# K/V store semaphores merged across chunks, and the softmax-weight semaphore given a running base of one

A Trainium2 kernel in raw Bass, reviewed for correctness before it was run.

## The reference

~~~python
import math
import jax, jax.numpy as jnp
from jax import lax
import numpy as np
D_MODEL = 1024
BATCH = 1
SEQ = 2048
DEPTH = 1
W_A = D_MODEL // 2
CONV_A_WIDTH = 31
DIFF_HEAD_DIM = 64
N_DIFF_HEADS = 4
W_B = N_DIFF_HEADS * 2 * DIFF_HEAD_DIM
W_C = D_MODEL // 2
CONV_C_WIDTH = 3
N_BRANCH = 3
Q_BLOCK = 128
NORM_EPS = 1e-6
SUBLN_EPS = 1e-5
SPLIT_SIZES = (W_A, W_A, W_A,
               W_B, W_B, W_B, W_B,
               W_C, W_C, W_C, W_C,
               N_BRANCH * D_MODEL)
N_IN = sum(SPLIT_SIZES)
SPLIT_IDX = tuple(int(i) for i in np.cumsum(SPLIT_SIZES)[:-1])
kernel_name = "hybrid_conformer_diffattn_shortconv_gated"
def rmsnorm(x, g, eps=NORM_EPS):
    xf = x.astype(jnp.float32)
    y = xf * lax.rsqrt(jnp.mean(xf * xf, axis=-1, keepdims=True) + eps)
    return (y * g.astype(jnp.float32)).astype(x.dtype)
def layernorm(x, g, b, eps=NORM_EPS):
    xf = x.astype(jnp.float32)
    mu = jnp.mean(xf, axis=-1, keepdims=True)
    var = jnp.mean(jnp.square(xf - mu), axis=-1, keepdims=True)
    y = (xf - mu) * lax.rsqrt(var + eps)
    return (y * g.astype(jnp.float32) + b.astype(jnp.float32)).astype(x.dtype)
def causal_depthwise_conv(u, w):
    k, c = w.shape
    return lax.conv_general_dilated(
        u, w[:, None, :].astype(u.dtype), window_strides=(1,), padding=[(k - 1, 0)],
        dimension_numbers=("NWC", "WIO", "NWC"), feature_group_count=c)
def diff_attention(q, k, v, lam):
    b, s, h, _, dh = q.shape
    nb = s // Q_BLOCK
    qf = q.astype(jnp.float32) * (dh ** -0.5)
    kf = k.astype(jnp.float32)
    vf = v.astype(jnp.float32)
    q_blocks = jnp.moveaxis(qf.reshape(b, nb, Q_BLOCK, h, 2, dh), 1, 0)
    starts = jnp.arange(nb, dtype=jnp.int32) * Q_BLOCK
    kpos = jnp.arange(s, dtype=jnp.int32)
    def one_block(args):
        qb, start = args
        scores = jnp.einsum("bqhmd,bkhmd->bhmqk", qb, kf)
        qpos = start + jnp.arange(Q_BLOCK, dtype=jnp.int32)
        causal = kpos[None, :] <= qpos[:, None]
        scores = jnp.where(causal, scores, -jnp.inf)
        p = jax.nn.softmax(scores, axis=-1)
        a = p[:, :, 0] - lam * p[:, :, 1]
        return jnp.einsum("bhqk,bkhe->bqhe", a, vf)
    o = lax.map(one_block, (q_blocks, starts))
    return jnp.moveaxis(o, 0, 1).reshape(b, s, h, 2 * dh)
def setup_inputs(seed: int = 0) -> dict:
    key = jax.random.key(seed)
    ks = jax.random.split(key, 20)
    f32 = jnp.float32
    nrm = lambda k, shape, scale: jax.random.normal(k, shape, f32) * scale
    return {
        "x": jax.random.normal(ks[0], (BATCH, SEQ, D_MODEL), f32),
        "norm_g": 1.0 + nrm(ks[1], (DEPTH, D_MODEL), 0.05),
        "w_in": nrm(ks[2], (DEPTH, D_MODEL, N_IN), D_MODEL ** -0.5),
        "gate_b": nrm(ks[3], (DEPTH, N_BRANCH * D_MODEL), 0.02),
        "conv_a_w": nrm(ks[4], (DEPTH, CONV_A_WIDTH, W_A), CONV_A_WIDTH ** -0.5),
        "conv_a_b": nrm(ks[5], (DEPTH, W_A), 0.02),
        "ln_a_g": 1.0 + nrm(ks[6], (DEPTH, W_A), 0.05),
        "ln_a_b": nrm(ks[7], (DEPTH, W_A), 0.02),
        "w_a_out": nrm(ks[8], (DEPTH, W_A, D_MODEL), W_A ** -0.5),
        "lam_q1": nrm(ks[9], (DEPTH, DIFF_HEAD_DIM), 0.1),
        "lam_k1": nrm(ks[10], (DEPTH, DIFF_HEAD_DIM), 0.1),
        "lam_q2": nrm(ks[11], (DEPTH, DIFF_HEAD_DIM), 0.1),
        "lam_k2": nrm(ks[12], (DEPTH, DIFF_HEAD_DIM), 0.1),
        "subln_g": 1.0 + nrm(ks[13], (DEPTH, 2 * DIFF_HEAD_DIM), 0.05),
        "w_b_out": nrm(ks[14], (DEPTH, W_B, D_MODEL), W_B ** -0.5),
        "conv_c_w": nrm(ks[15], (DEPTH, CONV_C_WIDTH, W_C), CONV_C_WIDTH ** -0.5),
        "w_c_out": nrm(ks[16], (DEPTH, W_C, D_MODEL), W_C ** -0.5),
        "w_o": nrm(ks[17], (DEPTH, D_MODEL, D_MODEL), D_MODEL ** -0.5),
        "final_g": 1.0 + nrm(ks[18], (D_MODEL,), 0.05),
    }
def reference(x, norm_g, w_in, gate_b, conv_a_w, conv_a_b, ln_a_g, ln_a_b, w_a_out,
              lam_q1, lam_k1, lam_q2, lam_k2, subln_g, w_b_out, conv_c_w, w_c_out,
              w_o, final_g):
    b, s, _ = x.shape
    for l in range(DEPTH):
        h = rmsnorm(x, norm_g[l])
        proj = h @ w_in[l].astype(h.dtype)
        (a_val, a_gate, a_z, q, k, v, b_z,
         c_b, c_c, c_x, c_z, gates) = jnp.split(proj, SPLIT_IDX, axis=-1)
        u = a_val * jax.nn.sigmoid(a_gate)
        u = causal_depthwise_conv(u, conv_a_w[l]) + conv_a_b[l].astype(u.dtype)
        u = jax.nn.silu(layernorm(u, ln_a_g[l], ln_a_b[l]))
        y_a = (u * jax.nn.silu(a_z)) @ w_a_out[l].astype(u.dtype)
        lam_init = 0.8 - 0.6 * math.exp(-0.3 * l)
        lam = (jnp.exp(jnp.sum(lam_q1[l].astype(jnp.float32) * lam_k1[l].astype(jnp.float32)))
               - jnp.exp(jnp.sum(lam_q2[l].astype(jnp.float32) * lam_k2[l].astype(jnp.float32)))
               + lam_init)
        qh = q.reshape(b, s, N_DIFF_HEADS, 2, DIFF_HEAD_DIM)
        kh = k.reshape(b, s, N_DIFF_HEADS, 2, DIFF_HEAD_DIM)
        vh = v.reshape(b, s, N_DIFF_HEADS, 2 * DIFF_HEAD_DIM)
        o = diff_attention(qh, kh, vh, lam)
        o = rmsnorm(o, subln_g[l], SUBLN_EPS) * (1.0 - lam_init)
        o = o.reshape(b, s, W_B).astype(x.dtype)
        y_b = (o * jax.nn.silu(b_z)) @ w_b_out[l].astype(o.dtype)
        yc = c_b * causal_depthwise_conv(c_c * c_x, conv_c_w[l])
        y_c = (yc * jax.nn.silu(c_z)) @ w_c_out[l].astype(yc.dtype)
        g = jax.nn.sigmoid(gates + gate_b[l].astype(gates.dtype)).reshape(b, s, N_BRANCH, D_MODEL)
        merged = g[:, :, 0] * y_a + g[:, :, 1] * y_b + g[:, :, 2] * y_c
        x = x + merged @ w_o[l].astype(merged.dtype)
    return rmsnorm(x, final_g)
_drawn_inputs = setup_inputs
def setup_inputs(seed=0):
    import zlib
    import numpy as np
    out = dict(_drawn_inputs(seed))
    spreads = {}
    factors = {'gate_b': 8.0,
     'conv_a_b': 8.0,
     'ln_a_g': 5.205,
     'ln_a_b': 24.757,
     'lam_q1': 30.025,
     'lam_k1': 44.299,
     'lam_k2': 34.584,
     'subln_g': 4.714,
     'lam_q2': 8.0}
    for name, (base, spread) in spreads.items():
        noise = np.random.default_rng([zlib.crc32(name.encode()), seed]).standard_normal(out[name].shape)
        drawn = base * np.exp(spread * noise) if base else spread * noise
        out[name] = __import__('jax').numpy.asarray(drawn.astype(out[name].dtype))
    for name, factor in factors.items():
        out[name] = (out[name] * factor).astype(out[name].dtype)
    return out
~~~

## The kernel before

This version passed the check below.

Parts that the change does not touch are left out, as marked.

~~~python
from contextlib import ExitStack, contextmanager
import concourse.bass as bass
from concourse import mybir
import numpy as np
F32 = mybir.dt.float32
F32R = mybir.dt.float32r
BF16 = mybir.dt.bfloat16
ALU = mybir.AluOpType
ACT = mybir.ActivationFunctionType
AX = mybir.AxisListType
P = 128
D = 1024
SEQ = 2048
CHUNK = 512
NCHUNK = SEQ // CHUNK
NT = CHUNK // P
KT = D // P
H = 4
KB = 4
TAPS_A = 31
TAPS_C = 3
HALO_A = TAPS_A - 1
HALO_C = TAPS_C - 1
HEAD_TILES = 11
Q_, K_, V_, BZ, AG, AV, AZ, CC_, CX, CB, CZ = range(HEAD_TILES)
SLOTS = HEAD_TILES - V_
M_OUT = 8
OUT_W = 5
OUT_G = 6
WO_T = 8
W_HEADS = H * HEAD_TILES
W_CHUNK = W_HEADS + M_OUT * OUT_W + WO_T
G_OUT = W_HEADS
G_WO = W_HEADS + M_OUT * OUT_G
G_CHUNK = G_WO + WO_T
BANK_CHUNK = G_WO // 2 + 1
NORM_EPS = 1e-6
SUBLN_EPS = 1e-5
LAM_INIT = 0.8 - 0.6 * 1.0
MASKED = -(2.0 ** 100)
FLT_MAX = float(np.finfo(np.float32).max)
OMAX = 2.0 ** 64
OSCALE = 2.0 ** -4
QSCALE = 0.125
COL_CW = 0
COL_CB = COL_CW + H * TAPS_A
COL_LG = COL_CB + H
COL_LB = COL_LG + H
COL_CC = COL_LB + H
COL_GB = COL_CC + H * TAPS_C
COL_SG = COL_GB + 3 * M_OUT
COLS = COL_SG + 1
def units_before(c):
    return sum(16 * (k + 1) for k in range(c))
def unit(c, hp, s, t, j):
    J = c + 1
    return units_before(c) + hp * (8 * J) + (s * 4 * J + t * J + j)
def head_at(c, hp, s):
    return 4 * c + 2 * hp + s
def tile_at(c, hp, s, t):
# ... lines 61 to 75 left out
def score_slot(c, s, t, j):
    return (s * 4 * (c + 1) + t * (c + 1) + j) % 2
def score_use(c, hp, s, t, j):
    J = c + 1
    k = score_slot(c, s, t, j)
    return units_before(c) // 2 + c * (2 - k) + 4 * J * hp + (s * 4 * J + t * J + j) // 2
def turn_before(c):
    return 8 * (c + 1) + sum(4 * (1 + 4 * (k + 1)) for k in range(c))
def input_turn(i):
    c = i // 8
    return i if c == 0 else turn_before(c - 1) + 4 * (1 + 4 * c) + i - 8 * c
def input_turned(i):
    return i + 1 + 6 * (i // 8)
def turned_before(c):
    return 8 * (c + 1) + 6 * c
def v_turned(c, hp, s):
    return turned_before(c) + 2 * hp + s + 1
def head_steps(c):
    return 2 * (TAPS_A - 1 + TAPS_C + NT * (5 + 3))
OUT_STEPS = 2
def turn_v(c, hp, s):
    J = c + 1
    return turn_before(c) + 2 * (1 + 4 * J) * hp + (1 + 4 * J) * s
def turn_unit(c, hp, s, t, j):
    return turn_v(c, hp, s) + 1 + t * (c + 1) + j
def o_use(c, hp, s, t):
    return 33 * c + 16 * hp + 8 * s + 2 * t
def width(c, t, j):
    return CHUNK if j < c else (t + 1) * P
def build(nc, x, w_stream, cols, norm_g, final_g, lam_v, out, kd, vd):
    with ExitStack() as ctx:
        def sb(name, shape, dt=F32):
            return ctx.enter_context(nc.sbuf_tensor(name, shape, dt))
        def psum(name, shape):
            return ctx.enter_context(nc.psum_tensor(name, shape, F32))
        def sem(name):
            return ctx.enter_context(nc.semaphore(name))
        hT = sb("hT", [P, 2, KT, CHUNK], F32R)
        KM = sb("KM", [P, 2, SEQ], F32R)
        VM = sb("VM", [P, SEQ // P, 2 * P], F32R)
        mTh = KM[:, :, :].rearrange("p m (k n) -> p (m k) n", n=CHUNK)
        mTl = VM[:, :, :].rearrange("p (m k) n -> p m (k n)", m=M_OUT)
        PX = sb("PX", [P, 2, SEQ])
        xres = PX[:, :, :].rearrange("p m (k n) -> p (m k) n", n=D)
        A = sb("A", [P, SEQ])
        AS = A[:, :].rearrange("p (h n) -> p h n", n=CHUNK)
        ZA = sb("ZA", [P, 2, KB, CHUNK], F32R)
        QM = ZA[:, 0, :, :]
        AT = ZA[:, 1, 0:2, :].rearrange("p a (b n) -> p a b n", b=4)
        ZB = sb("ZB", [P, 2, KB, CHUNK], F32R)
        ZC = sb("ZC", [P, 2, KB, CHUNK], F32R)
        Wraw = sb("Wraw", [P, 2, D])
        Whi = sb("Whi", [P, 2, D], F32R)
        Wlo = sb("Wlo", [P, 2, D], F32R)
        xrow = sb("xrow", [P, 2, D])
# ... lines 131 to 133 left out
        UC = sb("UC", [P, H, CHUNK])
        U = sb("U", [P, HALO_A + CHUNK])
        V2 = sb("V2", [P, HALO_C + CHUNK])
        VT = V2[:, 0:CHUNK]
        ACC = sb("ACC", [P, CHUNK])
        CT = sb("CT", [P, CHUNK])
        Y = sb("Y", [P, CHUNK])
        TG = sb("TG", [P, 2, CHUNK])
        SZB = sb("SZB", [P, CHUNK])
# ... lines 143 to 151 left out
        col = sb("col", [P, COLS])
        haloA = sb("haloA", [P, H, HALO_A])
        haloC = sb("haloC", [P, H, HALO_C])
        negm = sb("negm", [P, NCHUNK, 2])
        lsum = sb("lsum", [P, NCHUNK, 2])
        wexp = sb("wexp", [P, NCHUNK, 2])
        wl = sb("wl", [P, NCHUNK, 2])
        sc = sb("sc", [P, NCHUNK, 2])
        mmin = sb("mmin", [P, 2])
        Lt = sb("Lt", [P, 2])
        Lr = sb("Lr", [P, 2])
        lamv = sb("lamv", [P, 2])
        lamt = sb("lamt", [P, 4, 64])
        lamd = sb("lamd", [P, 4])
        stat = sb("stat", [P, 6, 4])
        nhalf = sb("nhalf", [P, 4])
        lnst = sb("lnst", [P, 5, NT])
        PJ = [psum(f"PJ{b}", [P, CHUNK]) for b in range(2)]
        SC = [psum(f"SC{b}", [P, 2, CHUNK]) for b in range(2)]
        TB = psum("TB", [P, CHUNK])
        OB = psum("OB", [P, CHUNK])
        par_in = sem("par_in")
        w_in0, w_in1 = sem("w_in0"), sem("w_in1")
        w_loaded = [w_in0, w_in1]
        x_loaded = [sem("x_loaded0"), sem("x_loaded1")]
        xres_loaded = sem("xres_loaded")
        k_loaded, v_loaded = sem("k_loaded"), sem("v_loaded")
        k_stored = [sem(f"k_stored{c}") for c in range(NCHUNK - 1)]
        v_stored = [sem(f"v_stored{c}") for c in range(NCHUNK - 1)]
        out_stored = sem("out_stored")
        w_hi, w_lo = sem("w_hi"), sem("w_lo")
        group_done = sem("group_done")
        pj_free = [sem("pj_free0"), sem("pj_free1")]
        sc_free = [sem("sc_free0"), sem("sc_free1")]
        tb_free, ob_free = sem("tb_free"), sem("ob_free")
        qk_done, t_done, pv_done = sem("qk_done"), sem("t_done"), sem("pv_done")
        turned = sem("turned")
        ot_done, var_done = sem("ot_done"), sem("var_done")
        qk_hi, v_hi = sem("qk_hi"), sem("v_hi")
        tanh_done = sem("tanh_done")
        negm_ready, wdiff_ready, wexp_done = sem("negm_ready"), sem("wdiff_ready"), sem("wexp_done")
        sc_ready, half_done, comb_done = sem("sc_ready"), sem("half_done"), sem("comb_done")
        at_hi = sem("at_hi")
        osq_done, ovar_ready, opow_done, on_ready = (
            sem("osq_done"), sem("ovar_ready"), sem("opow_done"), sem("on_ready"))
        o_ready = sem("o_ready")
        zb_hi, zb_lo = sem("zb_hi"), sem("zb_lo")
        zcf_ready, zc_hi, zc_lo = sem("zcf_ready"), sem("zc_hi"), sem("zc_lo")
        conv_done = sem("conv_done")
        const_ready, const_pool = sem("const_ready"), sem("const_pool")
        lam_dot, lam_exp = sem("lam_dot"), sem("lam_exp")
        ln_d, ln_sq, ln_var, ln_pow, ln_diag, ln_n, ln_tanh, zaf_ready, za_hi, za_lo = (
            sem("ln_d"), sem("ln_sq"), sem("ln_var"), sem("ln_pow"), sem("ln_diag"), sem("ln_n"),
            sem("ln_tanh"), sem("zaf_ready"), sem("za_hi"), sem("za_lo"))
        acc_ready, mt_hi, mt_lo = sem("acc_ready"), sem("mt_hi"), sem("mt_lo")
        xsq_done, xvar_ready, xpow_done, xn_ready, h_hi = (
# ... lines 208 to 224 left out
        def _(sp):
            def load_weights(w, wrapped, slot, cols_=D):
                wait(sp, w_hi, w - 1)
                wait(sp, w_lo, w - 1)
                if isinstance(wrapped, int):
                    src = w_stream[wrapped, :, 0:cols_]
                else:
                    src = w_stream[bass.ds(wrapped, 1), :, 0:cols_].rearrange("a p n -> p (a n)")
                sp.dma_start(Wraw[:, slot, 0:cols_], src).then_inc(w_loaded[slot], 16)
            def load_x(c, t):
                if c > 0:
                    wait(sp, zaf_ready, H * c)
                if t >= 2:
                    wait(sp, turned, input_turned(2 * (NT * c + t - 2) + 1))
                sp.dma_start(xrow[:, t % 2, :], x[0, c * CHUNK + t * P:c * CHUNK + (t + 1) * P, :]
                             ).then_inc(x_loaded[t % 2], 16)
            sp.dma_start(xrow[:, 0, :], x[0, 0:P, :]).then_inc(x_loaded[0], 16)
            sp.dma_start(gfull[:, :], norm_g[0:1, :].to_broadcast([P, D])).then_inc(par_in, 16)
            sp.dma_start(xrow[:, 1, :], x[0, P:2 * P, :]).then_inc(x_loaded[1], 16)
            load_weights(0, 0, 0)
            sp.dma_start(col[:, :], cols[:, :]).then_inc(par_in, 16)
            load_weights(1, 1, 1)
            sp.dma_start(lamt[:, :, :].rearrange("p a n -> p (a n)"),
                         lam_v[0:1, :].to_broadcast([P, 256])).then_inc(par_in, 16)
            sp.dma_start(ffull[:, :], final_g[0:1, :].to_broadcast([P, D])).then_inc(par_in, 16)
            load_x(0, 2)
            load_x(0, 3)
            for c in range(NCHUNK):
                done = c * CHUNK
                if c > 0:
                    sp.wait_ge(k_stored[c - 1], 16 * H)
                    sp.wait_ge(v_stored[c - 1], 16 * H)
                for loop in head_pairs(sp, c):
                    with loop as hp:
                        for s in range(2):
                            h = 2 * hp + s
                            for idx in range(HEAD_TILES):
                                w = weight_at(c, hp, s, idx) + 2
                                load_weights(w, w - W_CHUNK * c, bank_of(s, idx))
                                if idx == 0 and c > 0:
                                    sp.wait_ge(group_done, G_CHUNK * c)
                                    sp.wait_ge(qk_done, unit(c, hp, s, 0, 0))
                                    sp.dma_start(KM[:, :, 0:done].bitcast(F32), kd[bass.ds(h, 1), :, :, 0:done].rearrange(
                                        "a p m n -> p (a m) n")).then_inc(k_loaded, 16)
                                if idx == 1 and c > 0:
                                    sp.wait_ge(pv_done, unit(c, hp, s, 0, 0))
                                    sp.dma_start(VM[:, 0:done // P, :].bitcast(F32), vd[bass.ds(h, 1), :, 0:done // P, :].rearrange(
                                        "a p b n -> p (a b) n")).then_inc(v_loaded, 16)
                                if idx == 4 and c < NCHUNK - 1:
                                    wait(sp, pj_free[bank_of(s, K_)], bank_use(c, hp, s, K_) + 1)
                                    sp.dma_start(kd[bass.ds(h, 1), :, :, done:done + CHUNK].rearrange(
                                        "a p m n -> p (a m) n"), KM[:, :, done:done + CHUNK].bitcast(F32)
                                        ).then_inc(k_stored[c], 16)
                                    sp.wait_ge(tb_free, turn_v(c, hp, s) + 1)
                                    sp.dma_start(vd[bass.ds(h, 1), :, done // P:done // P + NT, :].rearrange(
                                        "a p b n -> p (a b) n"), VM[:, done // P:done // P + NT, :].bitcast(F32)
                                        ).then_inc(v_stored[c], 16)
                for loop in out_pairs(sp):
                    with loop as mp:
                        for s in range(2):
                            for r in range(OUT_W):
                                w = out_weight(c, mp, s, r) + 2
                                load_weights(w, w - W_CHUNK * c, (OUT_W * s + r) % 2)
                for i in range(WO_T):
                    w = W_CHUNK * c + W_CHUNK - WO_T + i + 2
                    if w < W_CHUNK * NCHUNK:
                        load_weights(w, w % W_CHUNK, i % 2)
                    if i == 0:
                        sp.wait_ge(comb_done, units_before(c + 1))
                        sp.dma_start(xres, x[0, done:done + CHUNK, :].rearrange("(t p) n -> p t n", p=P)
                                     ).then_inc(xres_loaded, 16)
                    if c + 1 < NCHUNK and i < NT:
                        load_x(c + 1, i)
                for t in range(NT):
                    sp.wait_ge(row_ready, NT * c + t + 1)
                    sp.dma_start(out[0, done + t * P:done + (t + 1) * P, :], xres[:, t, :]).then_inc(out_stored, 16)
            sp.wait_ge(out_stored, 16 * NT * NCHUNK)
        @block.tensor
        def _(pe):
            def project(bank, slot, ktiles, rhs, lo=0, hi=None, off=0):
                hi = 3 * ktiles if hi is None else hi
                for n in range(lo, hi):
                    k, q = n // 3, n % 3
                    wt = (Wlo if q == 2 else Whi)[:, slot, off + k * P:off + (k + 1) * P]
# ... lines 309 to 329 left out
            def scores(c, hp, s, t, j):
                k = score_slot(c, s, t, j)
                if t == 0 and j == 0:
                    pe.wait_ge(pj_free[bank_of(s, Q_)], bank_use(c, hp, s, Q_) + 1)
                    pe.wait_ge(pj_free[bank_of(s, K_)], bank_use(c, hp, s, K_) + 1)
                    if c > 0:
                        pe.wait_ge(k_loaded, 16 * (head_at(c - 1, hp, s) + 1))
                wait(pe, sc_free[k], score_use(c, hp, s, t, j))
                w = width(c, t, j)
# ... lines 339 to 354 left out
            def times_v(c, hp, s, t, j):
                pe.wait_ge(tb_free, turn_unit(c, hp, s, t, j) + 1)
                if j == 0:
                    wait(pe, ob_free, o_use(c, hp, s, t))
                    if t == 0:
                        pe.wait_ge(tb_free, turn_v(c, hp, s) + 1)
                        if c > 0:
                            pe.wait_ge(v_loaded, 16 * (head_at(c - 1, hp, s) + 1))
                nb = width(c, t, j) // P
                for b in range(nb):
# ... lines 365 to 443 left out
            for i in range(8):
                turn_input(i)
            for c in range(NCHUNK):
                pe.wait_ge(tb_free, input_turn(8 * c + 7) + 1)
                for loop in head_pairs(pe, c):
# ... lines 449 to 483 left out
                for i in range(WO_T):
# ... lines 485 to 505 left out
                    mm.then_inc(group_done, 1)
                    if c + 1 < NCHUNK:
                        turn_input(8 * (c + 1) + i)
        def next_head_weight(eng, split, c, hp, s, idx):
# ... lines 510 to 526 left out
        def hi_part(act, w, slot, used, turn):
            act.wait_ge(w_loaded[slot], 16 * turn)
            wait(act, group_done, used)
            act.activation(Whi[:, slot, :], Wraw[:, slot, :], ACT.Copy).then_inc(w_hi, 1)
        def lo_part(pool, w, slot, used, turn):
            pool.wait_ge(w_hi, w + 1)
            wait(pool, group_done, used)
            pool.tensor_tensor(Wlo[:, slot, :], Wraw[:, slot, :], Whi[:, slot, :].bitcast(F32),
                               ALU.subtract).then_inc(w_lo, 1)
        def za_hi_part(act, c, h):
            act.wait_ge(zaf_ready, H * c + h + 1)
            act.activation(ZA[:, 0, h, :], UC[:, h, :], ACT.Copy).then_inc(za_hi, 1)
        @block.scalar
        def _(act):
            def x_square(i):
                t = i % NT
                act.wait_ge(x_loaded[t % 2], 16 * (i // 2 + 1))
                wait(act, xvar_ready, i)
                act.activation(A[:, 0:D], xrow[:, t % 2, :], ACT.Square, accum_out=stat[:, 0, 0:1]).then_inc(xsq_done, 1)
            def x_hi(i):
                act.wait_ge(turned, input_turned(i))
                t, r = (i // 2) % NT, i % 2
                act.activation(hT[:, 0, 4 * r:4 * r + 4, t * P:(t + 1) * P],
                               TB[:, :].rearrange("p (k n) -> p k n", k=4), ACT.Copy).then_inc(h_hi, 1)
            def wexp_step(c, hp, s, t):
                J = c + 1
                if J > 1:
                    n = 16 * (c - 1) + 8 * hp + 4 * s + t
                    act.wait_ge(wdiff_ready, n + 1)
                    act.activation(wexp[:, 0:J, :], wexp[:, 0:J, :], ACT.Exp).then_inc(wexp_done, 1)
            def exp_unit(c, hp, s, t, j):
                J = c + 1
                u = unit(c, hp, s, t, j)
                k = score_slot(c, s, t, j)
                act.wait_ge(negm_ready, u + 1)
                wait(act, comb_done, u - J + 1)
                w = width(c, t, j)
                for m in range(2):
                    a = act.activation(PX[:, m, j * CHUNK:j * CHUNK + w], SC[k][:, m, 0:w], ACT.Exp,
                                       bias=negm[:, j, m:m + 1], accum_out=lsum[:, j, m:m + 1])
                a.then_inc(sc_free[k], 1)
            def scale_unit(c, hp, s, t, j):
                u = unit(c, hp, s, t, j)
                if j == 0:
                    act.wait_ge(sc_ready, tile_at(c, hp, s, t) + 1)
                wait(act, t_done, u - c)
                w = width(c, t, j)
                act.activation(A[:, j * CHUNK:j * CHUNK + w], PX[:, 0, j * CHUNK:j * CHUNK + w], ACT.Copy,
                               scale=sc[:, j, 0:1]).then_inc(half_done, 1)
            def at_hi_unit(c, hp, s, t, j):
                u = unit(c, hp, s, t, j)
                act.wait_ge(t_done, u + 1)
                wait(act, pv_done, u)
                nb = width(c, t, j) // P
                act.activation(AT[:, 0, 0:nb, :], TB[:, 0:nb * P].rearrange("p (b n) -> p b n", n=P),
                               ACT.Copy).then_inc(at_hi, 1)
            def o_square(c, hp, s, t):
                n = tile_at(c, hp, s, t)
                act.wait_ge(o_ready, n + 1)
                act.activation(osq[:, :], osq[:, :], ACT.Square, scale=OSCALE,
                               accum_out=stat[:, 0, 1:2]).then_inc(osq_done, 1)
            def zb_hi_tile(c, hp, s, t):
                n = tile_at(c, hp, s, t)
                act.wait_ge(ob_free, o_use(c, hp, s, t) + 2)
                act.activation(ZB[:, 0, bass.ds(2 * hp + s, 1), t * P:(t + 1) * P], zbf[:, :], ACT.Copy).then_inc(zb_hi, 1)
            def tile_act(c, hp, s, idx):
                b = bank_of(s, idx)
                src = PJ[b]
                hd = head_at(c, hp, s)
                if idx in (Q_, K_, BZ, AG, AZ, CZ):
                    act.wait_ge(group_done, group_at(c, hp, s, idx) + 1)
                if idx == Q_:
                    wait(act, qk_done, unit(c, hp, s, 0, 0))
                    for m in range(2):
                        for half in range(2):
                            a = act.activation(QM[64 * half:64 * half + 64, m, :], src[64 * m:64 * m + 64, :],
                                               ACT.Copy, scale=QSCALE)
                    a.then_inc(qk_hi, 1)
                if idx == K_:
                    if c < NCHUNK - 1:
                        wait(act, k_stored[c], 16 * (2 * hp + s))
                    for m in range(2):
                        a = act.activation(KM[0:64, m, c * CHUNK:(c + 1) * CHUNK], src[64 * m:64 * m + 64, :], ACT.Copy)
                    a.then_inc(qk_hi, 1)
                if idx in (BZ, AG, AZ, CZ):
                    n = (BZ, AG, AZ, CZ).index(idx)
                    s0, i0 = ((s - 1, AZ), (s - 1, CZ), (s, BZ), (s, AV))[n]
                    wait(act, pj_free[bank_of(s0, i0)], bank_use(c, hp, s0, i0) + 1)
                    a = act.activation(TG[:, n % 2, :], src[:, :], ACT.Tanh, scale=0.5)
                    a.then_inc(pj_free[b] if idx == AG else tanh_done, 1)
            def v_hi_part(c, hp, s):
                hd = head_at(c, hp, s)
                act.wait_ge(turned, v_turned(c, hp, s))
                wait(act, pv_done, unit(c, hp, s, 0, 0))
                if c < NCHUNK - 1:
                    wait(act, v_stored[c], 16 * (2 * hp + s))
                act.activation(VM[:, 4 * c:4 * c + 4, 0:P], TB[:, :].rearrange("p (b n) -> p b n", n=P),
                               ACT.Copy).then_inc(v_hi, 1)
            def zc_hi_part(c, hp, s):
                hd = head_at(c, hp, s)
                act.wait_ge(zcf_ready, hd + 1)
                act.activation(ZC[:, 0, bass.ds(2 * hp + s, 1), :], CT[:, :], ACT.Copy).then_inc(zc_hi, 1)
            def head(c, hp, s):
                next_head_weight(act, hi_part, c, hp, s, Q_)
                tile_act(c, hp, s, Q_)
                next_head_weight(act, hi_part, c, hp, s, K_)
                tile_act(c, hp, s, K_)
                for n in range(SLOTS):
                    idx = V_ + n
                    t, half = n // 2, n % 2
                    qk = [(t, j) for j in (2 * half, 2 * half + 1) if j <= c and n < 8]
                    tp = [(t - 1, j) for j in (2 * half, 2 * half + 1) if j <= c and n >= 2]
                    if half == 0 and n >= 4:
                        o_square(c, hp, s, n // 2 - 2)
                    if half == 0 and n >= 2:
                        wexp_step(c, hp, s, n // 2 - 1)
                    if half == 0 and n >= 2:
                        for j in range(c + 1):
                            scale_unit(c, hp, s, n // 2 - 1, j)
                    if qk and n > 0:
                        exp_unit(c, hp, s, *qk[0])
                    if n > 0:
                        tile_act(c, hp, s, idx - 1)
# ... lines 650 to 676 left out
                dst = (TG[:, 0, :], TG[:, 1, :], SZB[:, :])[g]
                act.activation(dst, PJ[g % 2][:, :], ACT.Tanh, scale=0.5,
                               bias=col[:, bass.ds(COL_GB + g * M_OUT + m, 1)]).then_inc(pj_free[g % 2], 1)
            def r_square(c, t):
                s0, v = ((pj_free[0], BANK_CHUNK * (c + 1)), (pj_free[1], BANK_CHUNK * (c + 1)), (ob_free, 33 * (c + 1)),
                         (sc_free[0], units_before(c + 1) // 2 + 2 * (c + 1)))[t]
                act.wait_ge(s0, v)
                wait(act, rvar_ready, NT * c + t)
                act.activation(A[:, D:2 * D], xres[:, t, :], ACT.Square, accum_out=stat[:, 0, 2:3]).then_inc(rsq_done, 1)
            act.wait_ge(par_in, 64)
            act.wait_ge(lam_dot, 1)
            act.activation(lamd[:, 2:4], lamd[:, 0:2], ACT.Exp).then_inc(lam_exp, 1)
            for i in range(NT):
                x_square(i)
                if i == 0:
                    hi_part(act, 0, 0, 0, 1)
                x_hi(2 * i)
                x_hi(2 * i + 1)
            for c in range(NCHUNK):
                for loop in head_pairs(act, c):
                    with loop as hp:
                        head(c, hp, 0)
                        head(c, hp, 1)
                for b in range(2):
                    act.wait_ge(pj_free[b], BANK_CHUNK * c + W_HEADS // 2)
                act.wait_ge(ob_free, 33 * c + 32)
                if c < NCHUNK - 1:
                    act.wait_ge(k_stored[c], 16 * H)
                    act.wait_ge(v_stored[c], 16 * H)
                for loop in out_pairs(act):
                    with loop as mp:
                        peeled = isinstance(mp, int)
                        for s in range(2):
                            m = 2 * mp + s
                            for g in range(OUT_G):
                                next_out_weight(act, hi_part, c, mp, s, g)
                                if g < 3:
                                    gate(c, mp, s, g)
                                if peeled and s == 0 and g == 0:
                                    for h in range(H):
                                        act.wait_ge(ln_d, H * c + h + 1)
                                        act.activation(AS[:, h, :], UC[:, h, :], ACT.Square).then_inc(ln_sq, 1)
                                if peeled and s == 0 and g == 2:
                                    for h in range(H):
                                        act.wait_ge(ln_n, H * c + h + 1)
                                        if h >= 2:
                                            act.wait_ge(zaf_ready, H * c + h - 1)
                                        act.activation((U if h % 2 == 0 else V2)[:, 0:CHUNK], UC[:, h, :], ACT.Tanh,
                                                       scale=0.5).then_inc(ln_tanh, 1)
                                        if h >= 1:
                                            za_hi_part(act, c, h - 1)
                                    za_hi_part(act, c, H - 1)
                            act.wait_ge(acc_ready, M_OUT * c + m + 1)
                            act.activation(mTh[:, bass.ds(m, 1), :], Y[:, :], ACT.Copy, scale=0.5).then_inc(mt_hi, 1)
                for i in range(WO_T):
                    if not (c == NCHUNK - 1 and i == WO_T - 1):
                        next_final_weight(act, hi_part, c, i)
                    if c + 1 < NCHUNK:
                        if i % 2 == 0:
                            x_square(NT * (c + 1) + i // 2)
# ... lines 737 to 740 left out
        def _(pool):
# ... lines 742 to 750 left out
            def head(c, hp, s):
# ... lines 752 to 759 left out
                power(c, 1, ovar_ready, tile_at(c, hp, s, NT - 1) + 1, opow_done)
                hd = head_at(c, hp, s)
                pool.wait_ge(zc_hi, hd + 1)
                dst = bass.ds(2 * hp + s, 1)
# ... lines 764 to 778 left out
            for i in range(NT):
                power(0, 0, xvar_ready, i + 1, xpow_done)
                if i == 0:
                    lo_part(pool, 0, 0, 0, 1)
            for c in range(NCHUNK):
                for loop in head_pairs(pool, c):
                    with loop as hp:
# ... lines 786 to 801 left out
                for i in range(WO_T):
                    if not (c == NCHUNK - 1 and i == WO_T - 1):
                        next_final_weight(pool, lo_part, c, i)
                    if c + 1 < NCHUNK and i % 2 == 0:
                        power(c, 0, xvar_ready, NT * (c + 1) + i // 2 + 1, xpow_done)
                for t in range(NT):
                    power(c, 2, rvar_ready, NT * c + t + 1, rpow_done)
        @block.vector
        def _(dve):
            steps = {"base": 0, "n": 0}
            def step(ins):
                ins.then_inc(dve_step, 1)
                steps["n"] += 1
                dve.wait_ge(dve_step, steps["base"] + steps["n"])
            def clamp(k, source, scale, eps, ready):
                step(dve.tensor_scalar(stat[:, 1, k:k + 1], source, scale, eps, ALU.mult, ALU.add))
                dve.tensor_scalar(stat[:, 3, k:k + 1], stat[:, 1, k:k + 1], FLT_MAX, None, ALU.is_le)
                dve.tensor_scalar(stat[:, 2, k:k + 1], stat[:, 1, k:k + 1], FLT_MAX, None, ALU.min).then_inc(ready, 1)
            def x_scale(i):
                t = i % NT
                dve.wait_ge(xsq_done, i + 1)
                clamp(0, stat[:, 0, 0:1], 1.0 / D, NORM_EPS, xvar_ready)
                dve.wait_ge(xpow_done, i + 1)
                dve.wait_ge(xvar_ready, i + 1)
                step(dve.tensor_tensor(stat[:, 5, 0:1], stat[:, 4, 0:1], stat[:, 3, 0:1], ALU.mult))
                dve.scalar_tensor_tensor(out=xrow[:, t % 2, :], in0=xrow[:, t % 2, :], scalar=stat[:, 5, 0:1],
                                         in1=gfull[:, :], op0=ALU.mult, op1=ALU.mult).then_inc(xn_ready, 1)
            def x_lo(i):
                dve.wait_ge(h_hi, i + 1)
                t, r = (i // 2) % NT, i % 2
                dst = (slice(4 * r, 4 * r + 4), slice(t * P, (t + 1) * P))
                dve.tensor_tensor(hT[:, 1, dst[0], dst[1]], TB[:, :].rearrange("p (k n) -> p k n", k=4),
                                  hT[:, 0, dst[0], dst[1]].bitcast(F32), ALU.subtract).then_inc(tb_free, 1)
            def max_unit(c, hp, s, t, j):
                u = unit(c, hp, s, t, j)
                k = score_slot(c, s, t, j)
                if c > 0 and j == 0:
                    wait(dve, wdiff_ready, 16 * (c - 1) + 8 * hp + 4 * s + t)
                dve.wait_ge(qk_done, u + 1)
                w = width(c, t, j)
                dve.tensor_reduce(negm[:, j, :], SC[k][:, :, 0:w], AX.X, ALU.max, negate=True).then_inc(negm_ready, 1)
            def stats_a(c, hp, s, t):
                J = c + 1
                last = (c, hp, s, t, J - 1)
                for j in range(max(0, J - 2), J):
                    dve.wait_ge(sc_free[score_slot(c, s, t, j)], score_use(c, hp, s, t, j) + 1)
                if J > 1:
                    dve.wait_ge(negm_ready, unit(*last) + 1)
                    step(dve.tensor_reduce(mmin[:, :], negm[:, 0:J, :].rearrange("p j m -> p m j"), AX.X, ALU.min))
                    for m in range(2):
                        a = dve.tensor_scalar(wexp[:, 0:J, m], negm[:, 0:J, m], mmin[:, m:m + 1], -1.0,
                                              ALU.subtract, ALU.mult)
                    a.then_inc(wdiff_ready, 1)
            def stats_b(c, hp, s, t):
                J = c + 1
                total = lsum[:, 0, :]
                if J > 1:
                    dve.wait_ge(wexp_done, 16 * (c - 1) + 8 * hp + 4 * s + t + 1)
                    step(dve.tensor_tensor(wl[:, 0:J, :], wexp[:, 0:J, :], lsum[:, 0:J, :], ALU.mult))
                    step(dve.tensor_reduce(Lt[:, :], wl[:, 0:J, :].rearrange("p j m -> p m j"), AX.X, ALU.add))
                    total = Lt[:, :]
                step(dve.reciprocal(Lr[:, :], total))
                if J > 1:
                    step(dve.tensor_tensor(mmin[:, :], Lr[:, :], lamv[:, :], ALU.mult))
                    for m in range(2):
                        a = dve.tensor_scalar(sc[:, 0:J, m], wexp[:, 0:J, m], mmin[:, m:m + 1], None, ALU.mult)
                else:
                    a = dve.tensor_tensor(sc[:, 0, :], Lr[:, :], lamv[:, :], ALU.mult)
                a.then_inc(sc_ready, 1)
                dve.wait_ge(sc_ready, tile_at(c, hp, s, t) + 1)
            def combine(c, hp, s, t, j):
                u = unit(c, hp, s, t, j)
                w = width(c, t, j)
                dve.wait_ge(half_done, u + 1)
                dve.scalar_tensor_tensor(out=A[:, j * CHUNK:j * CHUNK + w], in0=PX[:, 1, j * CHUNK:j * CHUNK + w],
                                         scalar=sc[:, j, 1:2], in1=A[:, j * CHUNK:j * CHUNK + w],
                                         op0=ALU.mult, op1=ALU.add).then_inc(comb_done, 1)
            def at_lo_unit(c, hp, s, t, j):
                u = unit(c, hp, s, t, j)
                dve.wait_ge(at_hi, u + 1)
                nb = width(c, t, j) // P
                dve.tensor_tensor(AT[:, 1, 0:nb, :], TB[:, 0:nb * P].rearrange("p (b n) -> p b n", n=P),
                                  AT[:, 0, 0:nb, :].bitcast(F32), ALU.subtract).then_inc(tb_free, 1)
            def o_sum(c, hp, s, t):
                n = tile_at(c, hp, s, t)
# ... lines 887 to 923 left out
            def tile_dve(c, hp, s, idx):
                b = bank_of(s, idx)
                src = PJ[b]
                hd = head_at(c, hp, s)
                h = 2 * hp + s
                grp = group_at(c, hp, s, idx)
# ... lines 930 to 990 left out
            def v_lo_part(c, hp, s):
                hd = head_at(c, hp, s)
                dve.wait_ge(v_hi, hd + 1)
                dve.tensor_tensor(VM[:, 4 * c:4 * c + 4, P:2 * P], TB[:, :].rearrange("p (b n) -> p b n", n=P),
                                  VM[:, 4 * c:4 * c + 4, 0:P].bitcast(F32), ALU.subtract).then_inc(tb_free, 1)
            TAPS = {4: (0, 6), 5: (6, 13), 6: (13, 19), 7: (19, 26), 8: (26, TAPS_A)}
# ... lines 997 to 1014 left out
                        for j in range(c + 1):
                            combine(c, hp, s, n // 2 - 1, j)
                    if half == 0 and n >= 4:
                        o_norm(c, hp, s, n // 2 - 2)
                    if n > 0:
                        tile_dve(c, hp, s, idx - 1)
                    if n == 1:
                        v_lo_part(c, hp, s)
                    if half == 0 and n >= 4:
                        zb_tile(c, hp, s, n // 2 - 2)
                    if tp:
                        at_lo_unit(c, hp, s, *tp[0])
                    for u in qk[1:]:
                        max_unit(c, hp, s, *u)
                    for u in tp[1:]:
                        at_lo_unit(c, hp, s, *u)
                    if n in TAPS:
                        conv_taps(c, hp, s, *TAPS[n])
                for j in range(2, c + 1):
                    at_lo_unit(c, hp, s, NT - 1, j)
                o_sum(c, hp, s, NT - 1)
                tile_dve(c, hp, s, CZ)
                o_var(c, hp, s, NT - 1)
                o_norm(c, hp, s, NT - 1)
                zb_tile(c, hp, s, NT - 1)
            dve.memset(haloA[:, :, :], 0.0)
            dve.memset(haloC[:, :, :], 0.0)
            dve.memset(lamv[:, :], 1.0)
            dve.wait_ge(par_in, 64)
            for k in range(2):
                a = dve.tensor_tensor_reduce(lamt[:, 2 * k, :], lamt[:, 2 * k, :], lamt[:, 2 * k + 1, :], 1.0, 0.0,
                                             ALU.mult, ALU.add, lamd[:, k:k + 1])
            a.then_inc(lam_dot, 1)
            dve.tensor_scalar(col[:, COL_CW:COL_CB], col[:, COL_CW:COL_CB], 0.5, None, ALU.mult)
            dve.tensor_scalar(col[:, COL_GB:COL_SG], col[:, COL_GB:COL_SG], 0.5, None, ALU.mult)
            step(dve.tensor_scalar(col[:, COL_SG:COLS], col[:, COL_SG:COLS], 1.0 - LAM_INIT, 0.5, ALU.mult, ALU.mult))
            dve.wait_ge(lam_exp, 1)
            step(dve.tensor_tensor(lamd[:, 0:1], lamd[:, 2:3], lamd[:, 3:4], ALU.subtract))
            step(dve.tensor_scalar(lamv[:, 1:2], lamd[:, 0:1], LAM_INIT, -1.0, ALU.add, ALU.mult))
            for i in range(NT):
                x_scale(i)
                x_lo(2 * i)
                x_lo(2 * i + 1)
            for c in range(NCHUNK):
                for loop in head_pairs(dve, c):
                    n0 = steps["n"]
                    with loop as hp:
                        if not isinstance(hp, int):
                            steps["base"] = hp * head_steps(c)
                        head(c, hp, 0)
                        head(c, hp, 1)
                    if c > 0:
                        assert steps["n"] - n0 == head_steps(c), (c, steps["n"] - n0)
                        steps["base"] = 0
                        steps["n"] = n0 + 2 * head_steps(c)
# ... lines 1070 to 1146 left out
                for i in range(WO_T):
                    if i == 4:
                        add_half(0)
                    if c + 1 < NCHUNK:
                        if i % 2 == 0:
                            x_scale(NT * (c + 1) + i // 2)
# ... lines 1153 to 1188 left out
def kernel(**inputs):
# ... lines 1190 to 1201 left out
    args = [nc.dram_tensor(k, a.shape, F32, kind="ExternalInput").ap() for k, a in arrays.items()]
    args.append(nc.dram_tensor("out", (1, SEQ, D), F32, kind="ExternalOutput").ap())
    kd = nc.dram_tensor("keys", (H, P, 2, SEQ), F32, kind="Internal").ap()
    vd = nc.dram_tensor("values", (H, P, SEQ // P, 2 * P), F32, kind="Internal").ap()
# ... lines 1206 to 1209 left out
~~~

## The change

The per-chunk lists `k_stored` and `v_stored` become one semaphore each, counted over the whole kernel, so every wait is a running total of heads stored so far. The count on `wdiff_ready` moves into one helper, `wdiff_at`, shared by the vector and scalar engines. A start-up `memset` gives that semaphore its first increment, so the first tile of chunk 1 waits for a positive value like every other tile. No data movement or arithmetic is meant to change.

~~~diff
--- before.py
+++ after.py
@@ -99,8 +99,10 @@
 def turn_unit(c, hp, s, t, j):
     return turn_v(c, hp, s) + 1 + t * (c + 1) + j
 def o_use(c, hp, s, t):
     return 33 * c + 16 * hp + 8 * s + 2 * t
+def wdiff_at(c, hp, s, t):
+    return 16 * (c - 1) + 8 * hp + 4 * s + t + 1
 def width(c, t, j):
     return CHUNK if j < c else (t + 1) * P
 def build(nc, x, w_stream, cols, norm_g, final_g, lam_v, out, kd, vd):
     with ExitStack() as ctx:
@@ -175,10 +177,9 @@
         w_loaded = [w_in0, w_in1]
         x_loaded = [sem("x_loaded0"), sem("x_loaded1")]
         xres_loaded = sem("xres_loaded")
         k_loaded, v_loaded = sem("k_loaded"), sem("v_loaded")
-        k_stored = [sem(f"k_stored{c}") for c in range(NCHUNK - 1)]
-        v_stored = [sem(f"v_stored{c}") for c in range(NCHUNK - 1)]
+        k_stored, v_stored = sem("k_stored"), sem("v_stored")
         out_stored = sem("out_stored")
         w_hi, w_lo = sem("w_hi"), sem("w_lo")
         group_done = sem("group_done")
         pj_free = [sem("pj_free0"), sem("pj_free1")]
@@ -251,10 +252,10 @@
             load_x(0, 3)
             for c in range(NCHUNK):
                 done = c * CHUNK
                 if c > 0:
-                    sp.wait_ge(k_stored[c - 1], 16 * H)
-                    sp.wait_ge(v_stored[c - 1], 16 * H)
+                    sp.wait_ge(k_stored, 16 * H * c)
+                    sp.wait_ge(v_stored, 16 * H * c)
                 for loop in head_pairs(sp, c):
                     with loop as hp:
                         for s in range(2):
                             h = 2 * hp + s
@@ -273,13 +274,13 @@
                                 if idx == 4 and c < NCHUNK - 1:
                                     wait(sp, pj_free[bank_of(s, K_)], bank_use(c, hp, s, K_) + 1)
                                     sp.dma_start(kd[bass.ds(h, 1), :, :, done:done + CHUNK].rearrange(
                                         "a p m n -> p (a m) n"), KM[:, :, done:done + CHUNK].bitcast(F32)
-                                        ).then_inc(k_stored[c], 16)
+                                        ).then_inc(k_stored, 16)
                                     sp.wait_ge(tb_free, turn_v(c, hp, s) + 1)
                                     sp.dma_start(vd[bass.ds(h, 1), :, done // P:done // P + NT, :].rearrange(
                                         "a p b n -> p (a b) n"), VM[:, done // P:done // P + NT, :].bitcast(F32)
-                                        ).then_inc(v_stored[c], 16)
+                                        ).then_inc(v_stored, 16)
                 for loop in out_pairs(sp):
                     with loop as mp:
                         for s in range(2):
                             for r in range(OUT_W):
@@ -550,10 +551,9 @@
                                TB[:, :].rearrange("p (k n) -> p k n", k=4), ACT.Copy).then_inc(h_hi, 1)
             def wexp_step(c, hp, s, t):
                 J = c + 1
                 if J > 1:
-                    n = 16 * (c - 1) + 8 * hp + 4 * s + t
-                    act.wait_ge(wdiff_ready, n + 1)
+                    act.wait_ge(wdiff_ready, wdiff_at(c, hp, s, t) + 1)
                     act.activation(wexp[:, 0:J, :], wexp[:, 0:J, :], ACT.Exp).then_inc(wexp_done, 1)
             def exp_unit(c, hp, s, t, j):
                 J = c + 1
                 u = unit(c, hp, s, t, j)
@@ -603,9 +603,9 @@
                                                ACT.Copy, scale=QSCALE)
                     a.then_inc(qk_hi, 1)
                 if idx == K_:
                     if c < NCHUNK - 1:
-                        wait(act, k_stored[c], 16 * (2 * hp + s))
+                        wait(act, k_stored, 16 * head_at(c, hp, s))
                     for m in range(2):
                         a = act.activation(KM[0:64, m, c * CHUNK:(c + 1) * CHUNK], src[64 * m:64 * m + 64, :], ACT.Copy)
                     a.then_inc(qk_hi, 1)
                 if idx in (BZ, AG, AZ, CZ):
@@ -618,9 +618,9 @@
                 hd = head_at(c, hp, s)
                 act.wait_ge(turned, v_turned(c, hp, s))
                 wait(act, pv_done, unit(c, hp, s, 0, 0))
                 if c < NCHUNK - 1:
-                    wait(act, v_stored[c], 16 * (2 * hp + s))
+                    wait(act, v_stored, 16 * head_at(c, hp, s))
                 act.activation(VM[:, 4 * c:4 * c + 4, 0:P], TB[:, :].rearrange("p (b n) -> p b n", n=P),
                                ACT.Copy).then_inc(v_hi, 1)
             def zc_hi_part(c, hp, s):
                 hd = head_at(c, hp, s)
@@ -700,10 +700,10 @@
                 for b in range(2):
                     act.wait_ge(pj_free[b], BANK_CHUNK * c + W_HEADS // 2)
                 act.wait_ge(ob_free, 33 * c + 32)
                 if c < NCHUNK - 1:
-                    act.wait_ge(k_stored[c], 16 * H)
-                    act.wait_ge(v_stored[c], 16 * H)
+                    act.wait_ge(k_stored, 16 * H * (c + 1))
+                    act.wait_ge(v_stored, 16 * H * (c + 1))
                 for loop in out_pairs(act):
                     with loop as mp:
                         peeled = isinstance(mp, int)
                         for s in range(2):
@@ -835,9 +835,9 @@
             def max_unit(c, hp, s, t, j):
                 u = unit(c, hp, s, t, j)
                 k = score_slot(c, s, t, j)
                 if c > 0 and j == 0:
-                    wait(dve, wdiff_ready, 16 * (c - 1) + 8 * hp + 4 * s + t)
+                    dve.wait_ge(wdiff_ready, wdiff_at(c, hp, s, t))
                 dve.wait_ge(qk_done, u + 1)
                 w = width(c, t, j)
                 dve.tensor_reduce(negm[:, j, :], SC[k][:, :, 0:w], AX.X, ALU.max, negate=True).then_inc(negm_ready, 1)
             def stats_a(c, hp, s, t):
@@ -855,9 +855,9 @@
             def stats_b(c, hp, s, t):
                 J = c + 1
                 total = lsum[:, 0, :]
                 if J > 1:
-                    dve.wait_ge(wexp_done, 16 * (c - 1) + 8 * hp + 4 * s + t + 1)
+                    dve.wait_ge(wexp_done, wdiff_at(c, hp, s, t))
                     step(dve.tensor_tensor(wl[:, 0:J, :], wexp[:, 0:J, :], lsum[:, 0:J, :], ALU.mult))
                     step(dve.tensor_reduce(Lt[:, :], wl[:, 0:J, :].rearrange("p j m -> p m j"), AX.X, ALU.add))
                     total = Lt[:, :]
                 step(dve.reciprocal(Lr[:, :], total))
@@ -1038,9 +1038,9 @@
                 o_norm(c, hp, s, NT - 1)
                 zb_tile(c, hp, s, NT - 1)
             dve.memset(haloA[:, :, :], 0.0)
             dve.memset(haloC[:, :, :], 0.0)
-            dve.memset(lamv[:, :], 1.0)
+            dve.memset(lamv[:, :], 1.0).then_inc(wdiff_ready, 1)
             dve.wait_ge(par_in, 64)
             for k in range(2):
                 a = dve.tensor_tensor_reduce(lamt[:, 2 * k, :], lamt[:, 2 * k, :], lamt[:, 2 * k + 1, :], 1.0, 0.0,
                                              ALU.mult, ALU.add, lamd[:, k:k + 1])
~~~

## The check

The check is the build for the chip, then a run in the instruction-level simulator with its race detector on. The run must end, and the outputs must be finite and agree with the reference within bounds. The ways it can end:

A. it passes
B. a data race: two accesses to the same memory (SBUF, PSUM or DRAM) that nothing orders, a PSUM bank conflict among them
C. a semaphore race: a wait that different increments can meet, or an increment or clear that is not ordered with a wait and can change what the wait sees
D. deadlock or hang: instructions wait on each other for ever, whether the build finds the cycle, the simulator stops, or the run times out
E. NaN or inf turns up in an output or on the way
F. wrong values: finite, but they differ from the reference by more than the check allows
G. a read of memory that was never written or still holds another tile's data, or an access out of bounds
H. the build refuses the kernel: no space, an operand or instruction that the hardware rules do not allow, or a check of the builder such as low-precision accumulation
I. the chip stops the program with an error

## The review, before the run

**Shared store semaphores (highest risk).** A semaphore shared by DMAs is safe only if no later DMA's partial increments can fill an earlier wait. The Trainium skill, "DMA: Bandwidth & Descriptors", warns of exactly this for two DMAs in flight on one semaphore. So the question is whether two K stores can be in flight together.

- Within a chunk, ACT executes `wait(act, k_stored, 16 * head_at(c, hp, s))` before it writes `KM[0:64, ...]` for that head. That value means every earlier head has been stored.
- SP issues this head's store only after `wait(sp, pj_free[bank_of(s, K_)], bank_use(c, hp, s, K_) + 1)`. That count marks the projected K tile as consumed, which includes the ACT copy. Store n+1 is therefore issued only after store n has fully landed.
- V has the same chain: `wait(act, v_stored, 16 * head_at(c, hp, s))`, then `v_hi`, then `v_lo_part` incrementing `tb_free`, then SP's `sp.wait_ge(tb_free, turn_v(c, hp, s) + 1)`, then the store.
- Across chunks, SP waits `16 * H * c` on both semaphores before chunk c. ACT waits `16 * H * (c + 1)` before the output phase reuses KM and VM as `mTh` and `mTl`.

At most one K store and one V store are in flight, on separate semaphores.

**Counts.** Stores happen for c = 0, 1, 2, four heads each, 16 per store.
- The total after each chunk is 64, 128, 192.
- SP waits 64, 128, 192 at c = 1, 2, 3. ACT's output-phase waits are 64, 128, 192 at c = 0, 1, 2.
- ACT's head waits are 0, 16, 32, 48 in chunk 0, then 64 to 112, then 128 to 176. The first is a constant zero, passed to `wait` as before.
- Head 0 of chunk 1 used to wait for zero and now waits for 64. ACT already waited for that value before its own output phase, so no cycle arises.
- Chunk 3 stores nothing, and its ACT waits stay behind `if c < NCHUNK - 1`.

**DRAM keys and values.** The reload of `kd[..., 0:done]` needs every earlier chunk. The cumulative wait of `64 * c` covers them all.

**`wdiff_ready`.** The increments are one from `dve.memset(lamv[:, :], 1.0).then_inc(wdiff_ready, 1)` and one from each `stats_a` with J > 1. That is 16 per chunk for c = 1 to 3, ending at 49. Let n = 16(c−1) + 8hp + 4s + t, so `wdiff_at` is n + 1.
- `max_unit` needs n earlier `stats_a` calls finished before `negm` is overwritten. With the base, that is n + 1 = `wdiff_at`. At c = 1, tile 0, it is 1, met by the memset alone.
- `wexp_step` needs this tile's `stats_a`: n + 2 = `wdiff_at + 1`. At n = 0 it waits for 2, so the memset cannot release it early. At n = 47 it waits for 49, the last value reached.
- `stats_b` waits on `wexp_done`, which has no extra increment. Its count is n + 1 = `wdiff_at`, without the extra one. This is the easiest line to get wrong, and it is right.

Every `wdiff_ready` increment comes from DVE in program order. `max_unit` waits out the earlier ones before the next tile, so no wait can be met by a different set of increments.

**Loop trips.** `wdiff_at` and `head_at` are linear in `hp`, like the expressions they replace. Direct `wait_ge` with such values is already used for `qk_done` and `negm_ready`.

**Rest.** No tile, bank, shape, dtype or arithmetic instruction changes. `lamv` gets the same writes in the same order. The semaphore count drops by four.

**Least trust.** The place is the off-by-one family around `wdiff_at`, together with any use of these semaphores in lines not shown. A leftover `k_stored[c]` would fail the build, and a leftover `wdiff_ready` wait would be one short. Every visible use is converted consistently. The DVE lo-part writes to KM can be ordered through `qk_hi`, so they need no store wait of their own.

Chances: A 94%, B 1%, C 2%, D 1%, E 0.3%, F 0.7%, G 0.3%, H 0.6%, I 0.1%.

Forecast: A.

## The result

The version passed the check.

## Which parts matter

Each of these was run through the same check:

- the change without its part at lines 859 to 1042 (from `dve.wait_ge(wexp_done, 16 * (c - 1) + 8 * hp + 4 * s + t + 1)`) of the kernel before: deadlocked ("DeadlockException: Deadlock detected! / simulate(): machine quiescent with 5 timeline(s) still parked — deadlock: /   core 0 I-11826: parked on SemWait { wait: SyncWait { sync_type: semaphore, id: 129, ant_name: Some("negm_ready"), wait_mode: sem_ge_reg, wait_value: None, wait_reg: Some("Activation_tmp_11822") }, receive_overhead_ns: 4 }")

## Why

**What the runs decide.** The whole change passed. The change without its part at lines 859 to 1042 deadlocked. That part holds two edits.

- In `stats_b`, the old value `16 * (c - 1) + 8 * hp + 4 * s + t + 1` equals `wdiff_at(c, hp, s, t)`, so reverting it changes no number.
- The other is `dve.memset(lamv[:, :], 1.0).then_inc(wdiff_ready, 1)`. Of the two edits, only its loss changes a count.

**The deadlock, counted out.** With n = 16(c−1) + 8hp + 4s + t, `wdiff_at` is n + 1.

- The shown increments of `wdiff_ready` are the memset's one and one per `stats_a` call with J > 1. Without the memset, the count is 0 when chunk 1 begins.
- For the first tile of chunk 1 (hp, s, t all 0), `max_unit` comes first in code order. It executes `dve.wait_ge(wdiff_ready, wdiff_at(c, hp, s, t))`, a wait for 1, before the `tensor_reduce` that increments `negm_ready`.
- The holder, `stats_a` of the same tile, can only come later. It waits `dve.wait_ge(negm_ready, unit(*last) + 1)` before it increments `wdiff_ready`. DVE therefore waits for its own later instruction.
- ACT then stops in `exp_unit` at `act.wait_ge(negm_ready, u + 1)`. Chunk 0 gave 16 increments, and unit 16 needs 17.

The tool names an ACT wait on `negm_ready` with a register value, which fits. DVE's own stopping place is derived from the code; the message printed does not name it.

**With the base in place.** The total is 1 + 48 = 49.

- `max_unit` at n needs n + 1: the memset and n finished `stats_a` calls. This keeps `negm` from being overwritten while an earlier `stats_a` still reads it.
- `wexp_step` needs n + 2, which includes this tile's `stats_a`. The last wait, at n = 47, is 49. Dropping its `+ 1` would let ACT apply `Exp` to `wexp` before DVE has written this tile's values (not run).
- `stats_b` waits on `wexp_done`, which has no base, so n + 1 is right. Adding one there would ask for an increment that only the next tile brings, and for 49 of 48 at the end (not run).

**The merged store semaphores.** Three chunks of four heads at 16 each give 64, 128 and 192. SP's waits `16 * H * c` and ACT's waits `16 * H * (c + 1)` meet those totals.

By the printed code, two stores on one semaphore do not overlap; for K this assumes that the `pj_free` increment follows the ACT copy. ACT waits `16 * head_at(c, hp, s)` before writing the head's K or V, and SP stores only after `pj_free` (K) or `tb_free` (V) says that the tile is finished. Across chunks, SP's own wait closes the gap.

The slip here would be to keep `16 * (2 * hp + s)`. In chunk 1 the semaphore already stands at 64, so ACT's wait would no longer cover the previous head's store (not run).

**Not settled.** No run leaves out the store part alone, nor separates the `wdiff_at` edits in `max_unit` and `wexp_step`. The increment of `pj_free` for the K tile and the body of `wait` are in lines left out. That the increment follows the ACT copy fits the hi/lo split but is not shown.

## On a chip

Nothing shown was run on a chip. The Trainium skill, in "DMA: Bandwidth & Descriptors", says that two DMAs in flight on one semaphore can meet a wait before the first has fully landed. As far as the printed code shows, at most one K store and one V store are in flight at a time, so that hazard should not arise; a clean chip run would be evidence for this but not proof.

## The review in hindsight

The forecast was right. The deciding step was to count `wdiff_ready` from the new base: "At c = 1, tile 0, it is 1, met by the memset alone." The run without the memset's increment agrees, since it deadlocked. The review also separated `wdiff_at` on `wdiff_ready`, which has the base, from `wdiff_at` on `wexp_done`, which has none, and judged each correctly.

For the merged semaphores it asked the right question, whether two stores on one semaphore can be in flight together, and answered it from both ends: ACT's wait before the write and SP's wait before the store. The weakest link was the statement that the `pj_free` count for the K tile "includes the ACT copy". That rests on lines left out, so it could only be inferred.

It did not spell out that losing the memset's increment would make DVE wait for its own later `stats_a`. "Met by the memset alone" contains that conclusion.

## What to carry to other kernels

When a semaphore gains a starting increment, recount every wait on it, and leave alone the waits on other semaphores that use the same index expression. A base increment and the waits that assume it belong together: here, taking the increment out while keeping the shifted waits deadlocked. When several DMA semaphores become one, make every wait cumulative, and check that no later DMA's partial increments can fill an earlier wait; here the next store on it is issued only after the last has fully landed.
